# A change to a kernel

A Trainium2 kernel in Tile. Each change is traced through the code before it is run; then its result is given, and at the end why.

## The inputs

From the reference program:

~~~python
D_MODEL = 1024
BATCH = 1
SEQ = 1024
DEPTH = 2
DEC_BATCH = 8
DEC_SEQ = 1
PAST_LEN = 8192
PAGE_SIZE = 128
N_MIXERS = 2
N_RET_LAYERS = (DEPTH + 1) // 2
N_MLP_LAYERS = DEPTH // 2
RET_HEADS = 4
RET_DK = D_MODEL // RET_HEADS
RET_DV = 2 * RET_DK
RET_QKW = RET_HEADS * RET_DK
RET_VW = RET_HEADS * RET_DV
RET_CHUNK = 128
ROPE_BASE = 10000.0
MLP_WIDTH = 2 * D_MODEL
MLP_GROUPS = 8
MLP_GW = MLP_WIDTH // MLP_GROUPS
MLP_CHUNK = 128
ALPHA = (2 * DEPTH) ** 0.25
BETA = (8 * DEPTH) ** -0.25
LN_EPS = 1e-5
kernel_name = 'retnet_gmlp_interleaved_step'
_first_inputs = setup_inputs
_narrow_inputs = setup_inputs
~~~

The reference program's inputs, by name, type and shape:

~~~text
x_prompt: float32 [1, 1024, 1024]
x_sample: float32 [8, 1, 1024]
state_ret: float32 [1, 8, 4, 256, 512]
ln_gain: float32 [2, 1024]
ln_bias: float32 [2, 1024]
w_in_ret: float32 [1, 1024, 6144]
gn_gain_ret: float32 [1, 2048]
w_out_ret: float32 [1, 2048, 1024]
w_in_mlp: float32 [1, 1024, 6144]
ln_gain_mlp: float32 [1, 2048]
ln_bias_mlp: float32 [1, 2048]
w_spatial: float32 [1, 8, 128, 128]
b_spatial: float32 [1, 8, 128]
w_out_mlp: float32 [1, 2048, 1024]
~~~

## The kernel

This version passes the check below. Parts that the changes do not touch are left out, as marked.

~~~python
import math
from contextlib import ExitStack
import numpy as np
import concourse.bass as bass
import concourse.tile as tile
from concourse import mybir
from concourse._compat import with_exitstack
from concourse.masks import make_identity
F32 = mybir.dt.float32
F32R = mybir.dt.float32r
AF = mybir.ActivationFunctionType
ALU = mybir.AluOpType
PSUM = bass.MemoryType.PSUM
DRAM = bass.MemoryType.DRAM
D = 1024
SEQ = 1024
NB = 8
T = SEQ + NB
H = 4
DV = 512
KT = 8
TB = SEQ // 128
CH = 256
NCH = SEQ // CH
GR = 8
MW = 2048
PAST = 8192
ALPHA = 4.0 ** 0.25
EPS = 1e-5
CW = 344
# ... lines 31 to 33 left out
def retnet_gmlp_step(ctx: ExitStack, tc: tile.TileContext, a, o):
    nc = tc.nc
    act, dve, pool, pe, sp = nc.scalar, nc.vector, nc.gpsimd, nc.tensor, nc.sync
    ctx.enter_context(tc.manual_schedule())
    const = ctx.enter_context(tc.tile_pool(name="const", bufs=1))
    xp = ctx.enter_context(tc.tile_pool(name="xp", bufs=2))
    big = ctx.enter_context(tc.tile_pool(name="big", bufs=NSLOT))
    small = ctx.enter_context(tc.tile_pool(name="small", bufs=2))
    psp = ctx.enter_context(tc.tile_pool(name="psp", bufs=8, space=PSUM))
    dram = ctx.enter_context(tc.tile_pool(name="dram", bufs=1, space=DRAM))
    def S(name, shape=(128, T), dt=F32):
        return big.tile(list(shape), dt, tag="s", name=name)
    def PS(name):
        return psp.tile([128, 512], F32, tag="ps", name=name)
    def f(ap):
        return ap.bitcast(F32)
    def mm(out, lhs, rhs, start, stop):
        pe.matmul(out, lhs, rhs, start=start, stop=stop)
# ... lines 52 to 55 left out
    ident = const.tile([128, 128], F32, name="ident")
# ... lines 57 to 65 left out
    xd = const.tile([128, KT, 16], F32R, name="xd")
    yd = const.tile([128, 16, 16], F32R, name="yd")
    gd = const.tile([128, 16, NB], F32, name="gd")
    kd_dec = const.tile([128, H, 2, NB], F32, name="kd_dec")
# ... lines 70 to 73 left out
    qk_s = [dram.tile([128, 4, SEQ], F32, name=f"qk_s{h}") for h in range(H)]
    v_s = [dram.tile([128, TB, DV], F32, name=f"v_s{h}") for h in range(H)]
    g_s = [dram.tile([128, 4, SEQ], F32, name=f"g_s{h}") for h in range(H)]
    vd_s = [dram.tile([NB, DV], F32, name=f"vd_s{h}") for h in range(H)]
    x1_s = dram.tile([TB, 128, D], F32, name="x1_s")
    x1d_s = dram.tile([NB, D], F32, name="x1d_s")
    gv_s = [dram.tile([128, TB, 256], F32, name=f"gv_s{g}") for g in range(GR)]
    y_s = [dram.tile([128, 4, SEQ], F32, name=f"y_s{q}") for q in range(4)]
    raw, W = {}, {}
    NP = a["w"].shape[0]
    def wload(p):
        if p >= NP or p in raw:
# ... lines 86 to 120 stand in the diff
        hh, ll = W[p][half]
        return hh[:, k * cols:(k + 1) * cols], ll[:, k * cols:(k + 1) * cols]
    def fm_piece(p, xh, xl, evac, kt_outer=False, per_group=None):
        def one(ps, kt, blk, c):
            wh, wl = wk(p, kt, 4, 256)
            wh, wl = wh[:, blk * 128:blk * 128 + 128], wl[:, blk * 128:blk * 128 + 128]
            sl = slice(c * CW, (c + 1) * CW)
            mm3(ps[:, :CW], wh, wl, xh[:, kt, sl], xl[:, kt, sl], kt == 0, kt == KT - 1)
        if kt_outer:
            pss = {(c, b): PS(f"fm{p}_{c}_{b}") for c in range(3) for b in range(2)}
# ... lines 131 to 149 left out
    def tm_piece(p, xh, xl, xdec, evac, evac_dec, order=None, hook=None):
# ... lines 151 to 160 left out
        ps = PS(f"tmd{p}")
        for kt in range(KT):
            wh, wl = wk(p, kt, 4, 256)
# ... lines 164 to 166 left out
    def dec_fold(ps, n, name):
        t16 = small.tile([16, 512], F32, tag="t16", bufs=1, name=f"t16{name}")
        t8 = small.tile([NB, 512], F32, tag="t8", bufs=1, name=f"t8{name}")
        r8 = small.tile([NB, 512], F32, tag="r8", bufs=1, name=f"r8{name}")
        act.copy(t16[:, :n], ps[:16, :n])
        sp.dma_start(t8[:, :n], t16[8:16, :n])
        dve.tensor_tensor(r8[:, :n], t16[:8, :n], t8[:, :n], ALU.add)
        return r8
    def rstd_of(var, eps, np_, n, name):
        t = small.tile([128, 8], F32, tag="rs_t", name=f"rst{name}")
        r = small.tile([128, 8], F32, tag="rs_r", name=f"rsr{name}")
        if isinstance(eps, float):
            dve.tensor_scalar(t[:np_, :n], var, eps, None, ALU.add)
        else:
            dve.tensor_tensor(t[:np_, :n], var, eps, ALU.add)
        pool.tensor_tensor(r[:np_, :n], t[:np_, :n], mhalf[:np_, :n], ALU.pow)
# ... lines 183 to 214 stand in the diff
    def rotary(p, h, is_k):
        st = {}
        def evac(c, p1, p2):
            if c == 0:
                st["o"] = (S(f"ro{p}_0"), S(f"ro{p}_1"))
            o1, o2 = st["o"]
            tmp = S(f"rt{p}_{c}", (128, 2, CW))
            sl = slice(c * CW, (c + 1) * CW)
            dve.tensor_tensor(o1[:, sl], p1[:, :CW], cos[:, sl], ALU.mult)
            dve.tensor_tensor(tmp[:, 1], p1[:, :CW], sin[:, sl], ALU.mult)
            dve.tensor_tensor(tmp[:, 0], p2[:, :CW], sin[:, sl], ALU.mult)
            dve.tensor_tensor(o2[:, sl], p2[:, :CW], cos[:, sl], ALU.mult)
            pool.tensor_tensor(o1[:, sl], o1[:, sl], tmp[:, 0], ALU.subtract)
# ... lines 228 to 242 stand in the diff
        def evac(i, ps):
            if i % 4 == 0:
                st["t"] = S(f"v{p}_{i}", (128, 4, 256))
            t = st["t"]
            act.activation(t[:, i % 4, :], ps[:, :256], AF.Copy, scale=gneg[:, 2 * h + i % 2:2 * h + i % 2 + 1])
            if i % 4 == 3:
                sp.dma_start(v_s[h][:, i - 3:i + 1, part * 256:(part + 1) * 256], t)
        def dec(ps):
            r = dec_fold(ps, 256, f"v{p}")
            sp.dma_start(vd_s[h][:, part * 256:(part + 1) * 256], r[:, :256])
        return evac, dec
    def g_evac(p, h, part):
        st = {}
        def evac(c, p1, p2):
            if c == 0:
                st["t"] = (S(f"g{p}_0"), S(f"g{p}_1"))
            sl = slice(c * CW, (c + 1) * CW)
            for b, ps in enumerate((p1, p2)):
                t = st["t"][b]
                act.activation(t[:, sl], ps[:, :CW], AF.Silu)
                if c == 2:
# ... lines 264 to 303 stand in the diff
        y = small.tile([128, 4, NB], F32, tag="ydf", name=f"ydf{h}")
        for e in range(4):
            eb = 4 * h + e
# ... lines 307 to 354 stand in the diff
        if n >= NS:
            return
        h, c = divmod(n, NCH)
        r = R[n]
        r["qk"] = S(f"qk{n}", (128, 4, CH))
        r["v"] = S(f"vv{n}", (128, 2, DV))
        r["g"] = S(f"gg{n}", (128, 4, CH))
        sp.dma_start(r["qk"], qk_s[h][:, :, c * CH:(c + 1) * CH])
        sp.dma_start(r["v"], v_s[h][:, 2 * c:2 * c + 2, :])
        sp.dma_start(r["g"], g_s[h][:, :, c * CH:(c + 1) * CH])
    def r_split(n):
        if n >= NS:
            return
        r = R[n]
        for k in ("qk", "v"):
            hh = S(f"{k}h{n}", (128, 1024), F32R)
            ll = S(f"{k}l{n}", (128, 1024), F32R)
            src = r[k].rearrange("p a b -> p (a b)")
            act.copy(hh, src)
            pool.tensor_tensor(ll, src, f(hh), ALU.subtract)
            r[k + "h"], r[k + "l"] = hh, ll
    def r_pre(n):
# ... lines 377 to 379 left out
        ps = PS(f"kt{n}")
        for jb in range(2):
            for d in range(2):
                pe.transpose(ps[:, jb * 256 + d * 128:jb * 256 + (d + 1) * 128],
                             r["qk"][:, 2 + d, jb * 128:(jb + 1) * 128], ident)
        kd = S(f"kd{n}", (128, 2, 512), F32R)
        act.copy(kd[:, 0, :], ps)
        dve.tensor_tensor(kd[:, 1, :], ps, f(kd[:, 0, :]), ALU.subtract)
        r["kd"] = kd
        sc = PS(f"sc{n}")
        hh, ll = r["qkh"], r["qkl"]
        for jb in range(2):
            for d in range(2):
                ks = slice((2 + d) * CH + jb * 128, (2 + d) * CH + (jb + 1) * 128)
# ... lines 394 to 400 stand in the diff
        r["p"] = phl
    Tst = {}
    def r_state(n):
        h, c = divmod(n, NCH)
        r = R[n]
        kd, vh, vl = r["kd"], r["vh"], r["vl"]
        g256 = GAMMA[h] ** CH
        pss = []
        for d in range(2):
            ps = PS(f"st{n}_{d}")
# ... lines 411 to 422 left out
        if c < NCH - 1:
            sh = S(f"sh{n}", (128, 2, DV), F32R)
            sl = S(f"sl{n}", (128, 2, DV), F32R)
# ... lines 426 to 432 left out
    def r_inner(n):
        r = R[n]
        c = n % NCH
        r["o"] = [PS(f"o{n}_{ib}") for ib in range(2)]
        phl, vh, vl = r["p"], r["vh"], r["vl"]
        for ib in range(2):
            for jb in range(ib + 1):
                cs = slice(jb * CH + ib * 128, jb * CH + (ib + 1) * 128)
                vs = slice(jb * DV, (jb + 1) * DV)
                mm3(r["o"][ib], phl[:, 0, cs], phl[:, 1, cs], vh[:, vs], vl[:, vs], jb == 0, c == 0 and jb == ib)
    def r_cross(n):
        r = R[n]
        if n % NCH == 0:
            return
        sh, sl = r["s"]
        for ib in range(2):
            for d in range(2):
                qs = slice(d * CH + ib * 128, d * CH + (ib + 1) * 128)
                mm3(r["o"][ib], r["qkh"][:, qs], r["qkl"][:, qs], sh[:, d, :], sl[:, d, :], False, d == 1)
    def r_norm(n):
        h, c = divmod(n, NCH)
        r = R[n]
        st = small.tile([128, 2, 6], F32, tag="st", name=f"st{n}")
        mv = small.tile([128, 2, 2], F32, tag="mv", name=f"mv{n}")
        for ib in range(2):
            dve.bn_stats(st[:, ib, :], r["o"][ib])
            dve.bn_aggr(mv[:, ib, :], st[:, ib, :])
        rs = rstd_of(mv[:, :, 1], epsg[:, 2 * h:2 * h + 2], 128, 2, f"n{n}")
        nb = small.tile([128, 2], F32, tag="nb", name=f"nb{n}")
        dve.scalar_tensor_tensor(nb, mv[:, :, 0], -1.0, rs[:, 0:2], ALU.mult, ALU.mult)
        on = S(f"on{n}", (128, 2, DV))
        for ib in range(2):
            act.activation(on[:, ib, :], r["o"][ib], AF.Identity, bias=nb[:, ib:ib + 1], scale=rs[:, ib:ib + 1])
        r["on"] = on
    def r_y(n):
# ... lines 468 to 470 left out
        r = R[n]
        on = r["on"]
        for ep in range(2):
            ps = PS(f"y{n}_{ep}")
            for e in range(2):
                for ib in range(2):
                    pe.transpose(ps[:, e * CH + ib * 128:e * CH + (ib + 1) * 128],
                                 on[:, ib, (2 * ep + e) * 128:(2 * ep + e + 1) * 128], ident)
            for e in range(2):
                eb = 4 * h + 2 * ep + e
# ... lines 481 to 592 stand in the diff
                pe.transpose(ps[:, k * 128:(k + 1) * 128], t[:, (half * 4 + k) * 128:(half * 4 + k + 1) * 128], ident)
            sl = slice(tb * 128, (tb + 1) * 128)
            k4 = slice(half * 4, half * 4 + 4)
# ... lines 596 to 615 stand in the diff
        if tb == 4:
            wload(33)
        if tb >= 4:
# ... lines 619 to 625 stand in the diff
        def evac(i, ps):
            if i % 4 == 0:
                st["t"] = S(f"gv{g}_{i}", (128, 4, 256))
            t = st["t"]
            act.activation(t[:, i % 4, :], ps[:, :256], AF.Gelu)
            dve.bn_stats(vst[:, i, g, :], t[:, i % 4, :])
            if i % 4 == 3:
                sp.dma_start(gv_s[g][:, i - 3:i + 1, :], t)
        def dec(ps):
            r = dec_fold(ps, 256, f"gv{g}")
            act.activation(vd[g // 4][:, (g % 4) * 256:(g % 4 + 1) * 256], r[:, :256], AF.Gelu)
        return evac, dec
    p = 32
    for g in range(GR):
        ev, dec = gv_evac(g)
# ... lines 641 to 647 stand in the diff
    for tb in range(TB):
# ... lines 649 to 675 stand in the diff
        act.copy(mdT[:, 8 * i:8 * i + 8, :], ps[:, :8 * NB].rearrange("p (k t) -> p k t", k=8))
    y1d = const.tile([128, 16, 16], F32R, name="y1d")
    G = [dict() for _ in range(GR + 2)]
    def s_load(g):
        if g >= GR:
            return
        G[g]["v"] = []
        for half in range(2):
            t = S(f"lv{g}_{half}", (128, 4, 256))
            sp.dma_start(t, gv_s[g][:, half * 4:half * 4 + 4, :])
            G[g]["v"].append(t)
        gbw = S(f"gbw{g}", (128, 640))
        gt, bt, wr = gbw[:, 0:256], gbw[:, 256:512], gbw[:, 512:640]
# ... lines 689 to 691 left out
        G[g].update(gt=gt, bt=bt, wr=wr)
    def s_prep(g, part):
# ... lines 694 to 696 left out
        if part == 0:
            wr = q["wr"]
# ... lines 699 to 706 left out
        half, sub = divmod(part, 2)
# ... lines 708 to 712 left out
        if sub == 1:
            hh = S(f"vh{g}_{half}", (128, 4, 256), F32R)
            ll = S(f"vl{g}_{half}", (128, 4, 256), F32R)
# ... lines 716 to 718 left out
    def s_mix(g):
        q = G[g]
        wh, wl = q["w"]
        q["m"] = []
        for half in range(2):
            hh, ll = q["vhl"][half]
            t = S(f"mx{g}_{half}", (128, 4, 256))
            for c in range(2):
                ps = PS(f"mx{g}_{half}_{c}")
                mm3(ps, wh, wl, hh[:, 2 * c:2 * c + 2, :], ll[:, 2 * c:2 * c + 2, :], True, True)
                act.activation(t[:, 2 * c:2 * c + 2, :], ps.rearrange("p (a b) -> p a b", a=2), AF.Identity,
                               bias=bsp[:, g:g + 1])
            q["m"].append(t)
    def s_y(g, blk):
        q = G[g]
        fb = 2 * g + blk
        ug = q["u"][blk]
        for half in range(2):
# ... lines 737 to 746 stand in the diff
        dve.tensor_tensor(t, mdT[:, fb, :], ug[:, SEQ:T], ALU.mult)
        dve.tensor_copy(y1d[:, fb, 0:8], t)
        dve.tensor_tensor(y1d[:, fb, 8:16], t, f(y1d[:, fb, 0:8]), ALU.subtract)
    def ug_evac(g, func, key):
        def evac(c, p1, p2):
            if c == 0:
                G[g][key] = (S(f"{key}{g}_0"), S(f"{key}{g}_1"))
            sl = slice(c * CW, (c + 1) * CW)
# ... lines 755 to 766 stand in the diff
                    s_load(1)
            else:
                if i == 0:
                    s_load(g + 1)
                if i == 3:
                    s_y(g - 1, 0)
                if i == 5:
                    s_y(g - 1, 1)
                    G[g - 1].clear()
# ... lines 776 to 800 stand in the diff
    xs = np.asarray(inp["x_sample"]).reshape(NB, D)
    xt = np.concatenate([x, xs], axis=0).T.reshape(KT, 128, T)
    def w_in(w):
        n = w.shape[1] // 256
        return w.reshape(2, 4, 128, n, 256).transpose(3, 0, 2, 1, 4).reshape(n, 2, 128, 1024)
    def w_out(w):
        return w.reshape(4, 2, 2, 128, 2, 512).transpose(0, 4, 1, 3, 2, 5).reshape(8, 2, 128, 1024)
    a0 = w_in(np.asarray(inp["w_in_ret"])[0])
    q, k, v, g = a0[0:4], a0[4:8], a0[8:16], a0[16:24]
    order = []
# ... lines 811 to 821 left out
    half = 128
# ... lines 823 to 857 left out
~~~

## The check

Each version is built for the chip and then run in the instruction-level simulator with its race detector on. The run must end, and the outputs must be finite and agree with the reference within bounds. A version can fail by a data race, a semaphore race, a deadlock, NaN or inf, wrong values, a read of memory that it has not written, or a refusal by the build. The simulator fills memory that was never written with NaN and refuses most reads of bytes that still belong to an earlier tile. Tile gives a tile its slot at its first write; tiles of one tag take their slots in the order in which the code first writes them, while other ready work may be reordered; a deadlock over slots is found when the kernel is built.

## Change 1, to the kernel above

~~~diff
--- before.py
+++ after.py
@@ -86,35 +86,44 @@
             return
         raw[p] = []
         for half in range(2):
-            t = S(f"wr{p}_{half}", (128, 1024))
-            sp.dma_start(t, a["w"][p, half])
-            raw[p].append(t)
-    def wsplit(p, part):
+            wload_half(p, half)
+    def wload_half(p, half, cuts=1):
+        t = S(f"wr{p}_{half}", (128, 1024))
+        n = 1024 // cuts
+        for i in range(cuts):
+            sp.dma_start(t[:, i * n:(i + 1) * n], a["w"][p, half][:, i * n:(i + 1) * n])
+        raw.setdefault(p, []).append(t)
+    def wsplit(p, part, cuts=1):
         if p >= NP:
             return
         half, lo = divmod(part, 2)
         if part == 0:
             W[p] = []
         src = raw[p][half]
+        n = 1024 // cuts
         if lo == 0:
             t = S(f"wh{p}_{half}", (128, 1024), F32R)
-            act.copy(t, src)
             W[p].append([t])
         else:
             t = S(f"wl{p}_{half}", (128, 1024), F32R)
-            dve.tensor_tensor(t, src, f(W[p][half][0]), ALU.subtract)
             W[p][half].append(t)
-    bg = []
-    def drain(n=1):
-        for _ in range(n):
-            if bg:
-                bg.pop(0)()
-    def stream_step(p, g, nxt=True):
-        if not nxt:
-            return
-        if g == 0:
+        for i in range(cuts):
+            cs = slice(i * n, (i + 1) * n)
+            if lo == 0:
+                act.copy(t[:, cs], src[:, cs])
+            else:
+                dve.tensor_tensor(t[:, cs], src[:, cs], f(W[p][half][0][:, cs]), ALU.subtract)
+    HOLD_LOAD, HOLD_SPLIT = (24, 25, 31, 32, 33, 63), (24, 31, 32, 63)
+    later = []
+    def run_later():
+        todo, later[:] = later[:], []
+        for fn in todo:
+            fn()
+    def stream_step(p, g):
+        run_later()
+        if g == 0 and p + 2 not in HOLD_LOAD:
             wload(p + 2)
-        if 1 <= g <= 4:
+        if 1 <= g <= 4 and p + 1 not in HOLD_SPLIT:
             wsplit(p + 1, g - 1)
     def wk(p, kt, n_kt_half, cols):
         half, k = divmod(kt, n_kt_half)
@@ -183,32 +192,47 @@
         return r
     xh = xp.tile([128, KT, T], F32R, tag="x", name="xh")
     xl = xp.tile([128, KT, T], F32R, tag="x", name="xl")
-    wload(0)
     xr = {}
     def xload(kt):
         xr[kt] = S(f"xr{kt}")
         sp.dma_start(xr[kt], a["xT"][kt])
-    for kt in range(3):
-        xload(kt)
+    wload_half(0, 0, 4)
+    xload(0)
+    xload(1)
+    wload_half(0, 1)
+    for part in range(2):
+        wsplit(0, part, 4)
     cos, sin = S("cos"), S("sin")
-    for part in range(4):
-        wsplit(0, part)
     def xsplit(kt):
-        if kt + 3 < KT:
-            xload(kt + 3)
-        act.copy(xh[:, kt, :], xr[kt])
-        (dve if kt % 2 == 0 else pool).tensor_tensor(xl[:, kt, :], xr[kt], f(xh[:, kt, :]), ALU.subtract)
+        if kt == 0:
+            xload(2)
+            xload(3)
+        if kt + 4 < KT:
+            xload(kt + 4)
+        cuts = 3 if kt == 0 else 1
+        n = T // cuts
+        eng = dve if kt % 2 == 0 or kt == 1 else pool
+        for i in range(cuts):
+            cs = slice(i * n, (i + 1) * n)
+            act.copy(xh[:, kt, cs], xr[kt][:, cs])
+            eng.tensor_tensor(xl[:, kt, cs], xr[kt][:, cs], f(xh[:, kt, cs]), ALU.subtract)
+        if kt == 1:
+            wsplit(0, 2)
+            wsplit(0, 3)
         if kt == 3:
+            wload(1)
             sp.dma_start(cos, a["cos"])
             sp.dma_start(sin, a["sin"])
-        if kt == 5:
-            wload(1)
             sp.dma_start(gneg, a["gneg"])
             sp.dma_start(epsg, a["epsg"])
             sp.dma_start(gng, a["gng"])
             sp.dma_start(bsp, a["bsp"])
             sp.dma_start(w00, a["ws"][:, 0, 0].partition_broadcast(NB))
             sp.dma_start(b00, a["bsr"][:, 0].partition_broadcast(NB))
+            wload(2)
+        if kt == 7:
+            for part in range(4):
+                wsplit(1, part)
     qza = S("qza", (128, H, 2, 128), F32R)
     pool.memset(f(qza), 0.0)
     qz = {h: qza[:, h] for h in range(H)}
@@ -228,15 +252,17 @@
             pool.tensor_tensor(o2[:, sl], o2[:, sl], tmp[:, 1], ALU.add)
             if c < 2:
                 return
-            for b, t in enumerate((o1, o2)):
-                sp.dma_start(qk_s[h][:, 2 * is_k + b, :], t[:, :SEQ])
-                td = t[:, SEQ:T]
-                if is_k:
-                    act.mul(kd_dec[:, h, b, :], td, 1.0 / 16.0)
-                else:
-                    z = qz[h]
-                    act.copy(z[:, b, 0:120:17], td)
-                    dve.tensor_tensor(z[:, b, 8:128:17], td, f(z[:, b, 0:120:17]), ALU.subtract)
+            def dec():
+                for b, t in enumerate((o1, o2)):
+                    sp.dma_start(qk_s[h][:, 2 * is_k + b, :], t[:, :SEQ])
+                    td = t[:, SEQ:T]
+                    if is_k:
+                        pool.tensor_scalar(kd_dec[:, h, b, :], td, 1.0 / 16.0, None, ALU.mult)
+                    else:
+                        z = qz[h]
+                        dve.tensor_copy(z[:, b, 0:120:17], td)
+                        dve.tensor_tensor(z[:, b, 8:128:17], td, f(z[:, b, 0:120:17]), ALU.subtract)
+            later.append(lambda: later.append(dec))
         return evac
     def v_evac(p, h, part):
         st = {}
@@ -264,40 +290,68 @@
                     sp.dma_start(g_s[h][:, 2 * part + b, :], t[:, :SEQ])
                     act.copy(gd[:, 4 * h + 2 * part + b, :], t[:, SEQ:T])
         return evac
-    dec_ps, vbc = {}, {}
-    s0t = {}
-    def dec_load(h, b):
+    dec_ps, vbc, U = {}, {}, {}
+    NU = H * NB
+    def dec_load(n):
+        if n >= NU:
+            return
+        h, b = divmod(n, NB)
         if b % 2 == 0:
-            vbc[h, b // 2] = S(f"vbc{h}_{b}", (128, 2, DV))
-            sp.dma_start(vbc[h, b // 2], vd_s[h][b:b + 2, :].partition_broadcast(128))
-        s0t[h, b] = S(f"s0_{h}_{b}", (128, 2, DV))
-        sp.dma_start(s0t[h, b], a["state"][b, h].rearrange("(d p) e -> p d e", p=128))
-    def dec_unit(h, b):
-        s = s0t.pop((h, b))
-        t = S(f"dt{h}_{b}", (128, 2, DV))
-        vb = vbc[h, b // 2][:, b % 2, :]
+            vbc[n // 2] = S(f"vbc{n}", (128, 2, DV))
+            sp.dma_start(vbc[n // 2], vd_s[h][b:b + 2, :].partition_broadcast(128))
+        U[n] = {"s": S(f"s0_{n}", (128, 2, DV))}
+        sp.dma_start(U[n]["s"], a["state"][b, h].rearrange("(d p) e -> p d e", p=128))
+    def dec_update(n):
+        if n >= NU:
+            return
+        h, b = divmod(n, NB)
+        s = U[n]["s"]
+        t = S(f"dt{n}", (128, 2, DV))
+        vb = vbc[n // 2][:, b % 2, :]
         for d in range(2):
             act.activation(t[:, d, :], vb, AF.Copy, scale=kd_dec[:, h, d, b:b + 1])
         dve.scalar_tensor_tensor(s, s, GAMMA[h], t, ALU.mult, ALU.add)
         sp.dma_start(o["rs"][b, h].rearrange("(d p) e -> p d e", p=128), s)
-        sh = S(f"dh{h}_{b}", (128, 2, DV), F32R)
-        sl = S(f"dl{h}_{b}", (128, 2, DV), F32R)
+    def dec_split(n):
+        if not 0 <= n < NU:
+            return
+        s = U[n]["s"]
+        sh = S(f"dh{n}", (128, 2, DV), F32R)
+        sl = S(f"dl{n}", (128, 2, DV), F32R)
         act.copy(sh, s)
         pool.tensor_tensor(sl, s, f(sh), ALU.subtract)
+        U[n]["hl"] = (sh, sl)
+    def dec_mm(n):
+        if not 0 <= n < NU:
+            return
+        h, b = divmod(n, NB)
+        sh, sl = U.pop(n)["hl"]
         if b == 0:
             dec_ps[h] = PS(f"dps{h}")
         for d in range(2):
             z = qz[h][:, d, b * 16:(b + 1) * 16]
             mm(dec_ps[h][:16, :], z, sh[:, d, :], b == 0 and d == 0, False)
             mm(dec_ps[h][:16, :], z, sl[:, d, :], False, b == NB - 1 and d == 1)
-    def dec_finish(h):
+        if b == NB - 1:
+            dec_norm(h)
+    def dec_step(n):
+        dec_load(n + 3)
+        dec_split(n - 1)
+        dec_update(n)
+        dec_mm(n - 2)
+    dec_r = {}
+    def dec_norm(h):
         r = dec_fold(dec_ps[h], DV, f"o{h}")
         st = small.tile([128, 2, 6], F32, tag="st", name=f"dst{h}")
         mv = small.tile([128, 2, 2], F32, tag="mv", name=f"dmv{h}")
-        dve.bn_stats(st[:NB, 0, :], r)
-        dve.bn_aggr(mv[:NB, 0, :], st[:NB, 0, :])
-        rs = rstd_of(mv[:NB, 0, 1:2], EPS, NB, 1, f"d{h}")
-        dve.tensor_scalar(r, r, mv[:NB, 0, 0:1], rs[:NB, 0:1], ALU.subtract, ALU.mult)
+        def norm():
+            dve.bn_stats(st[:NB, 0, :], r)
+            dve.bn_aggr(mv[:NB, 0, :], st[:NB, 0, :])
+            rs = rstd_of(mv[:NB, 0, 1:2], EPS, NB, 1, f"d{h}")
+            dve.tensor_scalar(r, r, mv[:NB, 0, 0:1], rs[:NB, 0:1], ALU.subtract, ALU.mult)
+        later.append(norm)
+        later.append(lambda: later.append(lambda: dec_y(h, r)))
+    def dec_y(h, r):
         ps = PS(f"dyt{h}")
         for e in range(4):
             pe.transpose(ps[:, e * NB:(e + 1) * NB], r[:, e * 128:(e + 1) * 128], ident[:NB, :NB])
@@ -307,48 +361,9 @@
             dve.scalar_tensor_tensor(y[:, e, :], ps[:, e * NB:(e + 1) * NB], gng[:, eb:eb + 1], gd[:, eb, :],
                                      ALU.mult, ALU.mult)
         e4 = slice(4 * h, 4 * h + 4)
-        act.copy(yd[:, e4, 0:8], y)
+        dve.tensor_copy(yd[:, e4, 0:8], y)
         dve.tensor_tensor(yd[:, e4, 8:16], y, f(yd[:, e4, 0:8]), ALU.subtract)
-    p = 0
-    for h in range(H):
-        for which in range(2):
-            if p == 0:
-                fm_piece(p, xh, xl, rotary(p, h, which), kt_outer=True, per_group=xsplit)
-                dve.tensor_copy(xd[:, :, 0:8], f(xh[:, :, SEQ:T]))
-                dve.tensor_copy(xd[:, :, 8:16], f(xl[:, :, SEQ:T]))
-                wload(2)
-                for part in range(4):
-                    wsplit(1, part)
-            else:
-                fm_piece(p, xh, xl, rotary(p, h, which))
-            p += 1
-        for part in range(2):
-            ev, dec = v_evac(p, h, part)
-            tm_piece(p, xh, xl, xd, ev, dec)
-            p += 1
-    for h in range(H):
-        units = list(range(NB))
-        for part in range(2):
-            def hook(g, h=h, part=part):
-                if part == 0 and g == 0:
-                    dec_load(h, 0)
-                    if h:
-                        dec_finish(h - 1)
-                if g in (1, 2, 3, 5):
-                    b = part * 4 + (1, 2, 3, 5).index(g)
-                    if b + 1 < NB:
-                        dec_load(h, b + 1)
-                    dec_unit(h, b)
-            if p == 23:
-                break_stream = True
-            fm_piece(p, xh, xl, g_evac(p, h, part), per_group=hook)
-            p += 1
-    dec_finish(H - 1)
-    mask = S("mask", (128, 2, CH))
-    pool.memset(mask, 1.0)
-    pool.affine_select(out=mask, in_=mask, pattern=[[-128, 2], [1, CH]], compare_op=ALU.is_ge,
-                       fill=0.0, base=0, channel_multiplier=-1)
-    yT = [xp.tile([128, KT, T], F32, tag="x", name=f"yT{i}") for i in range(2)]
+    yT, RC = [], {}
     NS = H * NCH
     R = [dict() for _ in range(NS + 3)]
     def r_load(n):
@@ -394,7 +409,7 @@
                 qs = slice(d * CH, (d + 1) * CH)
                 mm3(sc[:, jb * CH:(jb + 1) * CH], hh[:, ks], ll[:, ks], hh[:, qs], ll[:, qs], d == 0, d == 1)
         pt = S(f"p{n}", (128, 512))
-        dve.tensor_tensor(pt, sc, mask.rearrange("p a b -> p (a b)"), ALU.mult)
+        dve.tensor_tensor(pt, sc, RC["mask"].rearrange("p a b -> p (a b)"), ALU.mult)
         phl = S(f"phl{n}", (128, 2, 512), F32R)
         act.copy(phl[:, 0, :], pt)
         pool.tensor_tensor(phl[:, 1, :], pt, f(phl[:, 0, :]), ALU.subtract)
@@ -481,112 +496,162 @@
                 dve.scalar_tensor_tensor(yT[eb // 8][:, eb % 8, c * CH:(c + 1) * CH], ps[:, e * CH:(e + 1) * CH],
                                          gng[:, eb:eb + 1], r["g"][:, 2 * ep + e, :], ALU.mult, ALU.mult)
         r.clear()
-    r_load(0)
-    r_split(0)
-    r_load(1)
-    r_split(1)
-    r_pre(0)
-    r_load(2)
-    for n in range(NS):
-        r_pre(n + 1)
-        r_state(n)
-        r_inner(n)
-        r_y(n - 1)
-        r_cross(n)
-        r_norm(n)
-        r_split(n + 2)
-        r_load(n + 3)
-    r_y(NS - 1)
-    def out_proj(p0, ysrc, ydec, xres, xdres, layer, fin, fin_dec, tail, split_done=False):
-        pre = []
-        gain = bias = None
-        yhl = {}
-        def ysplit(q, t2):
+    class OutProj:
+        def __init__(self, p0, ysrc, yload, ydec, xres, xdres, layer):
+            self.p0, self.ysrc, self.yload, self.ydec = p0, ysrc, yload, ydec
+            self.xres, self.xdres, self.layer = xres, xdres, layer
+            self.pre, self.yhl, self.dps, self.L = {}, {}, [], {}
+        def ysplit(self, q, t2):
             if q > 3:
                 return
-            src = ysrc(q, t2)
-            hh = S(f"yh{p0}_{q}_{t2}", (128, 4, 256), F32R)
-            ll = S(f"yl{p0}_{q}_{t2}", (128, 4, 256), F32R)
+            src = self.ysrc(q, t2)
+            hh = S(f"yh{self.p0}_{q}_{t2}", (128, 4, 256), F32R)
+            ll = S(f"yl{self.p0}_{q}_{t2}", (128, 4, 256), F32R)
             act.copy(hh, src)
             (pool if t2 % 2 else dve).tensor_tensor(ll, src, f(hh), ALU.subtract)
-            yhl[q, t2] = (hh, ll)
-        for t2 in range(4):
-            ysplit(0, t2)
-        for tb in range(TB):
-            t = S(f"pre{p0}_{tb}", (128, D))
-            sp.dma_start(t, xres[tb * 128:(tb + 1) * 128, :])
-            pre.append(t)
-        pred = S(f"pred{p0}", (NB, D))
-        sp.dma_start(pred, xdres)
-        dps = [PS(f"pd{p0}_{n}") for n in range(2)]
-        def group(q, n, tb):
-            pp = p0 + 2 * q + n
+            self.yhl[q, t2] = (hh, ll)
+        def pre_load(self, tb):
+            if tb < TB:
+                t = self.pre[tb] = S(f"pre{self.p0}_{tb}", (128, D))
+                sp.dma_start(t, self.xres[tb * 128:(tb + 1) * 128, :])
+            elif tb == TB:
+                t = self.pre[tb] = S(f"pred{self.p0}", (NB, D))
+                sp.dma_start(t, self.xdres)
+        def group(self, q, n, tb):
+            pp = self.p0 + 2 * q + n
             ps = PS(f"op{pp}_{tb}")
-            hh, ll = yhl[q, tb // 2]
+            hh, ll = self.yhl[q, tb // 2]
             sl = slice((tb % 2) * 128, (tb % 2) * 128 + 128)
             for k in range(4):
                 wh, wl = wk(pp, k, 2, 512)
                 mm3(ps, hh[:, k, sl], ll[:, k, sl], wh, wl, k == 0, k == 3)
-            dst = pre[tb][:, n * 512:(n + 1) * 512]
+            dst = self.pre[tb][:, n * 512:(n + 1) * 512]
             if q == 0:
                 dve.scalar_tensor_tensor(dst, dst, ALPHA, ps, ALU.mult, ALU.add)
             else:
                 dve.tensor_tensor(dst, dst, ps, ALU.add)
-        def dec_group(q, n):
-            pp = p0 + 2 * q + n
+        def dec_group(self, q, n):
+            pp = self.p0 + 2 * q + n
             for k in range(4):
                 wh, wl = wk(pp, k, 2, 512)
-                lhs = ydec[:, 4 * q + k, :]
-                mm(dps[n][:16, :], lhs, wh, q == 0 and k == 0, False)
-                mm(dps[n][:16, :], lhs, wl, False, q == 3 and k == 3)
-        for q in range(3):
-            for n in range(2):
-                for tb in range(TB):
-                    stream_step(p0 + 2 * q + n, tb)
-                    group(q, n, tb)
-                    if n == 1 and tb % 2 == 1:
-                        ysplit(q + 1, tb // 2)
-                dec_group(q, n)
-        pl = p0 + 6
-        for part in range(4):
-            wsplit(pl + 1, part)
-        gain, bias = S(f"lng{p0}", (128, D)), S(f"lnb{p0}", (128, D))
-        sp.dma_start(gain, a["lng"][layer].partition_broadcast(128))
-        sp.dma_start(bias, a["lnb"][layer].partition_broadcast(128))
-        for n in range(2):
-            dec_group(3, n)
-        for n in range(2):
-            r = dec_fold(dps[n], 512, f"pd{p0}_{n}")
-            dve.scalar_tensor_tensor(pred[:, n * 512:(n + 1) * 512], pred[:, n * 512:(n + 1) * 512], ALPHA, r,
-                                     ALU.mult, ALU.add)
-        def ln(t, np_, name, deferred):
-            st = small.tile([128, 2, 6], F32, tag="st", name=f"lst{name}")
-            mv = small.tile([128, 2, 2], F32, tag="mv", name=f"lmv{name}")
+                lhs = self.ydec[:, 4 * q + k, :]
+                mm(self.dps[n][:16, :], lhs, wh, q == 0 and k == 0, False)
+                mm(self.dps[n][:16, :], lhs, wl, False, q == 3 and k == 3)
+        def dec_pre(self, n):
+            r = dec_fold(self.dps[n], 512, f"pd{self.p0}_{n}")
+            dst = self.pre[TB][:, n * 512:(n + 1) * 512]
+            dve.scalar_tensor_tensor(dst, dst, ALPHA, r, ALU.mult, ALU.add)
+        def stats(self, tb):
+            np_ = NB if tb == TB else 128
+            t = self.pre[tb]
+            st = small.tile([128, 2, 6], F32, tag="st", name=f"lst{self.p0}_{tb}")
+            mv = small.tile([128, 2, 2], F32, tag="mv", name=f"lmv{self.p0}_{tb}")
             for i in range(2):
                 dve.bn_stats(st[:np_, i, :], t[:, i * 512:(i + 1) * 512])
             dve.bn_aggr(mv[:np_, 0, :], st[:np_, :, :])
-            rs = rstd_of(mv[:np_, 0, 1:2], EPS, np_, 1, f"l{name}")
-            nb = small.tile([128, 2], F32, tag="nb", name=f"lnb{name}")
+            self.L[tb] = (mv, rstd_of(mv[:np_, 0, 1:2], EPS, np_, 1, f"l{self.p0}_{tb}"), np_)
+        def norm(self, tb, cuts=1):
+            mv, rs, np_ = self.L[tb]
+            t = self.pre[tb]
+            nb = small.tile([128, 2], F32, tag="nb", name=f"lnb{self.p0}_{tb}")
             dve.scalar_tensor_tensor(nb[:np_, 0:1], mv[:np_, 0, 0:1], -1.0, rs[:np_, 0:1], ALU.mult, ALU.mult)
-            act.activation(t, t, AF.Identity, bias=nb[:np_, 0:1], scale=rs[:np_, 0:1])
-            dve.tensor_tensor(t, t, gain[:np_, :], ALU.mult)
-            pool.tensor_tensor(t, t, bias[:np_, :], ALU.add)
-        for tb in range(TB):
-            for n in range(2):
-                group(3, n, tb)
-            if tb == 0:
-                ln(pred, NB, f"{p0}d", False)
-                fin_dec(pred)
-            ln(pre[tb], 128, f"{p0}_{tb}", False)
-            tail(tb)
-            fin(tb, pre[tb])
-    x1 = {}
+            n = D // cuts
+            for i in range(cuts):
+                cs = slice(i * n, (i + 1) * n)
+                act.activation(t[:, cs], t[:, cs], AF.Identity, bias=nb[:np_, 0:1], scale=rs[:np_, 0:1])
+        def affine(self, tb):
+            np_ = self.L[tb][2]
+            t, gain, bias = self.pre[tb], self.gain[:np_], self.bias[:np_]
+            a_, b_ = slice(0, 512), slice(512, 1024)
+            pool.tensor_tensor(t[:, a_], t[:, a_], gain[:, a_], ALU.mult)
+            dve.tensor_tensor(t[:, b_], t[:, b_], gain[:, b_], ALU.mult)
+            pool.tensor_tensor(t, t, bias, ALU.add)
+        def affine_last(self, tb, store):
+            t, gain, bias = self.pre[tb], self.gain, self.bias
+            for i in range(2):
+                cs = slice(i * 512, (i + 1) * 512)
+                dve.tensor_tensor(t[:, cs], t[:, cs], gain[:, cs], ALU.mult)
+                dve.tensor_tensor(t[:, cs], t[:, cs], bias[:, cs], ALU.add)
+                store(cs)
+        def run(self, fin, extra, last, early=None):
+            p0 = self.p0
+            self.dps = [PS(f"pd{p0}_{n}") for n in range(2)]
+            for q in range(3):
+                for n in range(2):
+                    for tb in range(TB):
+                        stream_step(p0 + 2 * q + n, tb)
+                        if q == 0 and n == 0:
+                            self.pre_load(tb + 2)
+                        if n == 1 and q < 3:
+                            if tb == 0:
+                                self.yload(q + 1, 0)
+                            if tb % 2 == 0 and tb < 6:
+                                self.yload(q + 1, tb // 2 + 1)
+                        if early:
+                            early(q, n, tb)
+                        self.group(q, n, tb)
+                        if n == 1 and tb % 2 == 1:
+                            self.ysplit(q + 1, tb // 2)
+                    self.dec_group(q, n)
+                    if q == 2 and n == 0:
+                        wload(p0 + 7)
+            self.gain, self.bias = S(f"lng{p0}", (128, D)), S(f"lnb{p0}", (128, D))
+            sp.dma_start(self.gain, a["lng"][self.layer].partition_broadcast(128))
+            sp.dma_start(self.bias, a["lnb"][self.layer].partition_broadcast(128))
+            self.group(3, 0, 0)
+            wsplit(p0 + 7, 0)
+            wsplit(p0 + 7, 1)
+            self.group(3, 0, 1)
+            wsplit(p0 + 7, 2)
+            wsplit(p0 + 7, 3)
+            for tb in range(TB):
+                run_later()
+                if tb + 2 < TB:
+                    self.group(3, 0, tb + 2)
+                extra(tb)
+                self.group(3, 1, tb)
+                self.stats(tb)
+                if tb:
+                    self.affine(tb - 1)
+                    fin(tb - 1, self.pre[tb - 1])
+                self.norm(tb, 2 if last and tb == TB - 1 else 1)
+                if tb == 1:
+                    for n in range(2):
+                        self.dec_group(3, n)
+                    self.dec_pre(0)
+                if tb == 2:
+                    self.dec_pre(1)
+                if tb == 3:
+                    self.stats(TB)
+                    self.norm(TB)
+                if tb == 4:
+                    self.affine(TB)
+                    fin(TB, self.pre[TB])
+            if last:
+                self.affine_last(TB - 1, lambda cs: fin(TB - 1, self.pre[TB - 1], cs))
+            else:
+                self.affine(TB - 1)
+                fin(TB - 1, self.pre[TB - 1])
+    x1 = {"pend": []}
     x1d = const.tile([128, KT, 16], F32R, name="x1d")
     def fin_b(tb, t):
-        sp.dma_start(x1_s[tb], t)
-        x1["pend"] = x1.get("pend", []) + [(tb, t)]
+        sp.dma_start(x1_s[tb] if tb < TB else x1d_s, t)
+        x1["pend"].append((tb, t))
     def x1_transpose():
         tb, t = x1["pend"].pop(0)
+        if "h" not in x1:
+            x1["h"] = xp.tile([128, KT, T], F32R, tag="x", name="x1h")
+            x1["l"] = xp.tile([128, KT, T], F32R, tag="x", name="x1l")
+        if tb == TB:
+            ps = PS("xtd")
+            for k in range(KT):
+                pe.transpose(ps[:, k * NB:(k + 1) * NB], t[:, k * 128:(k + 1) * 128], ident[:NB, :NB])
+            pk = ps[:, :KT * NB].rearrange("p (k t) -> p k t", k=KT)
+            act.copy(x1["h"][:, :, SEQ:T], pk)
+            dve.tensor_tensor(x1["l"][:, :, SEQ:T], pk, f(x1["h"][:, :, SEQ:T]), ALU.subtract)
+            dve.tensor_copy(x1d[:, :, 0:8], f(x1["h"][:, :, SEQ:T]))
+            dve.tensor_copy(x1d[:, :, 8:16], f(x1["l"][:, :, SEQ:T]))
+            return
         for half in range(2):
             ps = PS(f"xt{tb}_{half}")
             for k in range(4):
@@ -596,20 +661,10 @@
             p4 = ps.rearrange("p (k t) -> p k t", k=4)
             act.copy(x1["h"][:, k4, sl], p4)
             dve.tensor_tensor(x1["l"][:, k4, sl], p4, f(x1["h"][:, k4, sl]), ALU.subtract)
-    def fin_dec_b(t):
-        sp.dma_start(x1d_s, t)
-        x1["h"] = xp.tile([128, KT, T], F32R, tag="x", name="x1h")
-        x1["l"] = xp.tile([128, KT, T], F32R, tag="x", name="x1l")
-        ps = PS("xtd")
-        for k in range(KT):
-            pe.transpose(ps[:, k * NB:(k + 1) * NB], t[:, k * 128:(k + 1) * 128], ident[:NB, :NB])
-        pk = ps[:, :KT * NB].rearrange("p (k t) -> p k t", k=KT)
-        act.copy(x1["h"][:, :, SEQ:T], pk)
-        dve.tensor_tensor(x1["l"][:, :, SEQ:T], pk, f(x1["h"][:, :, SEQ:T]), ALU.subtract)
-        dve.tensor_copy(x1d[:, :, 0:8], f(x1["h"][:, :, SEQ:T]))
-        dve.tensor_copy(x1d[:, :, 8:16], f(x1["l"][:, :, SEQ:T]))
-    def tail_b(tb):
-        if tb >= 2:
+    def extra_b(tb):
+        if tb >= 3:
+            x1_transpose()
+        if tb == 6:
             x1_transpose()
         if tb == 3:
             wload(32)
@@ -619,7 +674,72 @@
             wsplit(32, tb - 4)
     def ysrc_b(q, t2):
         return yT[q // 2][:, (q % 2) * 4:(q % 2) * 4 + 4, t2 * 256:(t2 + 1) * 256]
-    out_proj(24, ysrc_b, yd, a["x"], a["xs"], 0, fin_b, fin_dec_b, tail_b)
+    outb = OutProj(24, ysrc_b, lambda q, t2: None, yd, a["x"], a["xs"], 0)
+    p = 0
+    for h in range(H):
+        for which in range(2):
+            if p == 0:
+                fm_piece(p, xh, xl, rotary(p, h, which), kt_outer=True, per_group=xsplit)
+                dve.tensor_copy(xd[:, :, 0:8], f(xh[:, :, SEQ:T]))
+                dve.tensor_copy(xd[:, :, 8:16], f(xl[:, :, SEQ:T]))
+            else:
+                fm_piece(p, xh, xl, rotary(p, h, which))
+            p += 1
+        for part in range(2):
+            ev, dec = v_evac(p, h, part)
+            tm_piece(p, xh, xl, xd, ev, dec)
+            p += 1
+    for n in range(3):
+        dec_load(n)
+    for h in range(H):
+        for part in range(2):
+            def hook(g, h=h, part=part):
+                if g in (1, 2, 4, 5):
+                    dec_step((2 * h + part) * 4 + (1, 2, 4, 5).index(g))
+                if h == H - 1 and part == 1:
+                    if g == 3:
+                        r_load(0)
+                    if g == 4:
+                        r_load(1)
+                    if g == 5:
+                        r_split(0)
+            fm_piece(p, xh, xl, g_evac(p, h, part), per_group=hook)
+            p += 1
+    yT.extend(xp.tile([128, KT, T], F32, tag="x", name=f"yT{i}") for i in range(2))
+    mask = RC["mask"] = S("mask", (128, 2, CH))
+    pool.memset(mask, 1.0)
+    pool.affine_select(out=mask, in_=mask, pattern=[[-128, 2], [1, CH]], compare_op=ALU.is_ge,
+                       fill=0.0, base=0, channel_multiplier=-1)
+    r_split(1)
+    dec_step(NU)
+    r_pre(0)
+    r_load(2)
+    for n in range(NS):
+        if n == 1:
+            dec_step(NU + 1)
+        if n >= 2:
+            run_later()
+        r_pre(n + 1)
+        r_split(n + 2)
+        r_state(n)
+        r_inner(n)
+        r_y(n - 1)
+        r_cross(n)
+        r_norm(n)
+        r_load(n + 3)
+        if n == NS - 5:
+            wload(24)
+        if n == NS - 4:
+            wload(25)
+        if n >= NS - 4:
+            wsplit(24, n - NS + 4)
+        if n == NS - 1:
+            for t2 in range(4):
+                outb.ysplit(0, t2)
+            outb.pre_load(0)
+            outb.pre_load(1)
+    r_y(NS - 1)
+    outb.run(fin_b, extra_b, False)
     vd = [S(f"vd{i}", (NB, 1024)) for i in range(2)]
     def gv_evac(g):
         st = {}
@@ -641,7 +761,7 @@
         hook = None
         if g == 0:
             def hook(i):
-                if x1["pend"] and i in (2, 4):
+                if x1["pend"] and i in (0, 1, 3):
                     x1_transpose()
         tm_piece(p, x1["h"], x1["l"], x1d, ev, dec, hook=hook)
         p += 1
@@ -649,27 +769,38 @@
         dve.bn_aggr(vmv[:, tb, :], vst[:, tb, :, :])
     rs = rstd_of(vmv[:, :, 1], EPS, 128, 8, "v")
     dve.tensor_copy(vrs, rs)
-    dst = small.tile([128, 4, 6], F32, tag="dst4", name="vdst")
-    dmv = small.tile([128, 2, 2], F32, tag="mv", name="vdmv")
-    for i in range(4):
-        dve.bn_stats(dst[:NB, i, :], vd[i // 2][:, (i % 2) * 512:(i % 2 + 1) * 512])
-    dve.bn_aggr(dmv[:NB, 0, :], dst[:NB, :, :])
-    drs = rstd_of(dmv[:NB, 0, 1:2], EPS, NB, 1, "vd")
-    def vdec(i):
+    VD = {}
+    def vd_stats():
+        dst = small.tile([128, 4, 6], F32, tag="dst4", bufs=1, name="vdst")
+        dmv = small.tile([128, 2, 2], F32, tag="dmv4", bufs=1, name="vdmv")
+        for i in range(4):
+            dve.bn_stats(dst[:NB, i, :], vd[i // 2][:, (i % 2) * 512:(i % 2 + 1) * 512])
+        dve.bn_aggr(dmv[:NB, 0, :], dst[:NB, :, :])
+        VD["m"] = dmv
+        drs = rstd_of(dmv[:NB, 0, 1:2], EPS, NB, 1, "vd")
+        VD["r"] = small.tile([128, 8], F32, tag="drs4", bufs=1, name="vdrs")
+        dve.tensor_copy(VD["r"][:NB, 0:1], drs[:NB, 0:1])
+    def vd_load(i):
         gb = S(f"vdg{i}", (NB, 1024))
         bb = S(f"vdb{i}", (NB, 1024))
         sl = slice(i * 1024, (i + 1) * 1024)
         sp.dma_start(gb, a["mlng"][0, sl].partition_broadcast(NB))
         sp.dma_start(bb, a["mlnb"][0, sl].partition_broadcast(NB))
+        VD[i] = (gb, bb)
+    def vd_norm(i):
+        gb, bb = VD[i]
+        sl = slice(i * 1024, (i + 1) * 1024)
         t = vd[i]
-        dve.scalar_tensor_tensor(t, t, dmv[:NB, 0, 0:1], gb, ALU.subtract, ALU.mult)
-        dve.scalar_tensor_tensor(t, t, drs[:NB, 0:1], bb, ALU.mult, ALU.add)
+        dve.scalar_tensor_tensor(t, t, VD["m"][:NB, 0, 0:1], gb, ALU.subtract, ALU.mult)
+        dve.scalar_tensor_tensor(t, t, VD["r"][:NB, 0:1], bb, ALU.mult, ALU.add)
         sp.dma_start(o["mv"][:, sl], t)
-        m = S(f"md{i}", (NB, 1024))
+        m = VD["d", i] = S(f"md{i}", (NB, 1024))
         for g in range(4):
             cs = slice(g * 256, (g + 1) * 256)
             gg = 4 * i + g
             dve.tensor_scalar(m[:, cs], t[:, cs], w00[:, gg:gg + 1], b00[:, gg:gg + 1], ALU.mult, ALU.add)
+    def vd_tr(i):
+        m = VD["d", i]
         ps = PS(f"md{i}")
         for k in range(8):
             pe.transpose(ps[:, k * NB:(k + 1) * NB], m[:, k * 128:(k + 1) * 128], ident[:NB, :NB])
@@ -737,10 +868,9 @@
             ps = PS(f"yt{g}_{blk}_{half}")
             for k in range(4):
                 pe.transpose(ps[:, k * 128:(k + 1) * 128], q["m"][half][:, k, blk * 128:(blk + 1) * 128], ident)
-            y = S(f"y{g}_{blk}_{half}", (128, 512)) if half == 0 else q["yt"]
-            q["yt"] = y
             if half == 0:
-                y = q["yt"] = S(f"yy{g}_{blk}", (128, 1024))
+                q["yt"] = S(f"yy{g}_{blk}", (128, 1024))
+            y = q["yt"]
             dve.tensor_tensor(y[:, half * 512:(half + 1) * 512], ps, ug[:, half * 512:(half + 1) * 512], ALU.mult)
         sp.dma_start(y_s[fb // 4][:, fb % 4, :], q["yt"])
         t = small.tile([128, NB], F32, tag="ydt", name=f"ydt{fb}")
@@ -755,12 +885,17 @@
             for b, ps in enumerate((p1, p2)):
                 act.activation(G[g][key][b][:, sl], ps[:, :CW], func)
         return evac
+    YC = {}
+    def yload_c(q, t2):
+        if q > 3:
+            return
+        t = YC[q, t2] = S(f"ly{q}_{t2}", (128, 4, 256))
+        sp.dma_start(t, y_s[q][:, :, t2 * 256:(t2 + 1) * 256])
+    outc = OutProj(56, lambda q, t2: YC.pop((q, t2)), yload_c, y1d, x1_s.rearrange("t p d -> (t p) d"), x1d_s, 1)
     s_load(0)
     for g in range(GR):
         def hook_u(i, g=g):
             if g == 0:
-                if i in (1, 2):
-                    vdec(i - 1)
                 if 2 <= i <= 5:
                     s_prep(0, i - 2)
                 if i == 5:
@@ -776,25 +911,41 @@
         def hook_g(i, g=g):
             if i == 0:
                 s_mix(g)
-            if i >= 2:
-                s_prep(g + 1, i - 2)
+            if g == 0:
+                if i == 0:
+                    vd_load(0)
+                    vd_load(1)
+                if i == 1:
+                    vd_stats()
+                if i in (3, 4):
+                    vd_norm(i - 3)
+            if g < GR - 1:
+                if i >= 2:
+                    s_prep(g + 1, i - 2)
+            else:
+                if i in (0, 2):
+                    yload_c(0, i)
+                    yload_c(0, i + 1)
+                if i in (1, 3):
+                    outc.ysplit(0, i - 1)
+                    outc.ysplit(0, i)
+                if i == 4:
+                    outc.pre_load(0)
+                    outc.pre_load(1)
+            if g == 0 and i == 5:
+                vd_tr(0)
+                vd_tr(1)
         fm_piece(40 + 2 * g, x1["h"], x1["l"], ug_evac(g, AF.Gelu, "u"), per_group=hook_u)
         fm_piece(41 + 2 * g, x1["h"], x1["l"], ug_evac(g, AF.Silu, "s"), per_group=hook_g)
         for b in range(2):
             u, s_ = G[g]["u"][b], G[g]["s"][b]
             pool.tensor_tensor(u, u, s_, ALU.mult)
-    s_y(GR - 1, 0)
-    s_y(GR - 1, 1)
-    G[GR - 1].clear()
-    def ysrc_c(q, t2):
-        t = S(f"ly{q}_{t2}", (128, 4, 256))
-        sp.dma_start(t, y_s[q][:, :, t2 * 256:(t2 + 1) * 256])
-        return t
-    def fin_c(tb, t):
-        sp.dma_start(o["yp"][tb * 128:(tb + 1) * 128, :], t)
-    def fin_dec_c(t):
-        sp.dma_start(o["ys"], t)
-    out_proj(56, ysrc_c, y1d, x1_s.rearrange("t p d -> (t p) d"), x1d_s, 1, fin_c, fin_dec_c, lambda tb: None)
+    def last_y(q, n, tb):
+        if q == 0 and n == 0 and tb in (2, 4):
+            s_y(GR - 1, tb // 2 - 1)
+    def fin_c(tb, t, cs=slice(0, D)):
+        sp.dma_start(o["ys"] if tb == TB else o["yp"][tb * 128:(tb + 1) * 128, cs], t[:, cs] if tb < TB else t)
+    outc.run(fin_c, lambda tb: None, True, last_y)
 def _arrays(inp):
     c = np.ascontiguousarray
     x = np.asarray(inp["x_prompt"]).reshape(SEQ, D)
~~~

### Trace

**Step 1, the diff in order.**
- Weights: `wload_half` and `wsplit` gain `cuts`. `stream_step` loses `nxt` and gains `HOLD_LOAD`, `HOLD_SPLIT` and `run_later`. Tag "s".
- Prologue: loads of w0, x, cos, sin and the small constants are reordered.
- `rotary`: the sample part is deferred through `later`; `kd_dec` moves to Pool, `qz` to Vector.
- Decode: `dec_load/update/split/mm/norm/y` become a pipeline over 32 units.
- Retention: `r_split(n+2)` moves earlier; `mask` goes through `RC`; w24 and w25 load inside the loop.
- `OutProj` replaces `out_proj`; `extra_b` and `x1_transpose` cover tb 8.
- `vdec` and the inline statistics before it become four functions; new small tags `dmv4`, `drs4`.
- `s_y(7)` moves into the last projection, with `yload_c` ahead.

**Step 2, does every weight piece load and split once, before use?** Piece 0 gets both halves by `wload_half`. `wsplit(0, 0..1)` comes early and `wsplit(0, 2..3)` at kt=1, before kt=4 reads half 1. Piece 1 loads at kt=3 and splits at kt=7; piece 2 loads at kt=3.
Pieces 24 and 25: `n == NS - 5` is 11 and `n == NS - 4` is 12; splits of 24 run at n=12..15. Piece 25 splits in `stream_step(24, 1..4)`. Piece 31 loads after q=2, n=0 and splits around `group(3,0,1)`. Pieces 32 and 33 load at tb=3 and tb=4 of `extra_b`. In the second projection 56 and 57 come from the stream and 63 by `wload(p0 + 7)`. The calls inside `fm_piece` and `tm_piece` are left out. The table is complete.

**Step 3, do the three cuts cover x?** T = 1032 and 1032/3 = 344. Four cuts of 1024 give 256 each. Both exact.

**Step 4, can the deferred rotary writes arrive late?** `later.append(lambda: later.append(dec))` fires two `run_later` calls on. The last rotary is p=13; the first decode matmul is in p≥16. `td` is SBUF and `kd_dec` is SBUF, so Pool may write it: the Trainium skill's GPSIMD page bars only PSUM. `z[:, b, 0:120:17]` has 8 columns, matching NB. Each closure holds its own `o1, o2`.

**Step 5, decode pipeline.** `dec_step(0)`: load 3, update 0, the rest return. `dec_step(9)`: load 12, split 8, update 9, mm 7, then `dec_norm(0)`, inside p=18. `dec_y(0)` needs `gd` rows 0..3, written by p=16 and 17: present. The last: `dec_step(32)` does split 31 and mm 30; `dec_step(33)` at n=1 does mm 31. Then norm runs at n=2 and `dec_y(3)` at n=3.
`r8` has bufs=1 and stays live between fold and `dec_y`; is another fold between? The next is eight units later, or in the projection. None intervenes. `dst`/`dmv` are requested early but first written in `norm`, where they take their slots.
`dec_ps[1]` starts at step 10, after the step-9 fold. One extra PSUM bank stays held; with kt, sc, two st and two o banks that is 7 of 8 in the loop.

**Step 6, are "s" slots enough in retention?** NSLOT is left out. A live count by code order at n=13, inside `r_split(15)`, when the last tile is written: mask 1; running state 1, if it is one tile (left out); g, on of 12: 2; R13 g, qkh, qkl, vh, vl, kd, phl: 7, plus its s pair: 2; R14: 7; R15 qk, v, g and four halves: 7; raw24 2, raw25 2, one W24 tile 1. Total 32. At `r_state(13)` v15 and kd13 are gone and sh, sl arrive: 32 again. At n=12, with c=0, the sum is lower; at n=14 no split remains.

**Step 7, what can NSLOT be?** A slot is 1032·4 = 4128 bytes; xp is 2·33024 = 66048. The SBUF page gives about 208 KiB = 212992 usable. With 32 slots: 132096 + 66048 = 198144. Left: about 14,800. Known small: three fold tiles 6144; ident 512, xd 512, yd 1024, gd 512, kd_dec 256, y1d 1024, x1d 512: 4352. Left-out statistics and constants likely add 2 to 3 KiB, and the small tags come on top. So whether 32 slots fit turns on the small tags; 33 do not. `dst4` going to bufs=1 saves 96 bytes while `dmv4` and `drs4` add two small tiles, so growth is about nil. If NSLOT is below 32, the build might find a cycle at n=13; the count by code order alone does not show one. This remains open and is the main risk.

**Step 8, other slot peaks.** Decode mid-run: weights 11, qza 1, g output 2, s 5, hl 4, vbc 3: 26. Last projection, q=0, n=1, tb=4: pre 9, W 8, raw 3, y halves 8, one prefetched load: 29. q=0, n=0, tb=4 with `s_y(7,1)`: pre 7, W 8, raw 2, halves 8, u 1, mx 2, yy 1: 29. hook_g at g=0, i=3: weights 10, u/s/mx 6, group-1 tiles about 5, vd 2, gb/bb 4, md 1: at most 28. All below the n=13 peak.

**Step 9, early reads of yT.** `outb.ysplit(0, t2)` at n=15 precedes `r_y(15)`. It reads yT[0] rows 0..3, head 0; `r_y(15)` writes eb 12..15 in yT[1]. Disjoint. `yT` first writes come after the last read of xh in p=23.

**Step 10, x1 order.** pend fills 0,1,2,3,8,4,5,6,7. Pops: tb=3,4,5 take 0,1,2; tb=6 takes 3 and 8; tb=7 takes 4, appended at tb=5. The hook at i=0,1,3 takes 5,6,7, all before block 5 if blocks go in order (left out). The first pop allocates x1h and x1l, after all yT splits in q≤2. Tile 8 fills x1d before piece 32.

**Step 11, OutProj arithmetic.** q=3: `group(3,0,·)` runs two ahead; both halves are in before `stats(tb)`. mv and rs of tb last from `stats` to `norm`, with `affine(tb-1)` touching neither; bufs=2 holds. `dec_group(3)` at tb=1 closes dps; `dec_pre(0)`, `dec_pre(1)`, `stats(8)` follow in order. `affine` covers 0:512 and 512:1024, then bias. `affine_last` stores each half after its add.

**Step 12, gMLP tail.** `yload_c(0, ·)` in g=7 reads y_s[0], written by groups 0 and 1. y_s[3] gets rows 2,3 at q=0; it is read at q=2, n=1. y1d rows 14, 15 are written at q=0 and read at q=3. `vd_tr` at hook_g(0), i=5, precedes `s_y(0,0)`, the first reader of mdT. `VD["r"]` is copied out of rs_r before reuse.

**Step 13, weighing.** No wrong value, race or unwritten read follows from the printed lines. The riskiest new access is the slot taken in `r_split(15)` at n=13, 32 live tiles by code order against an unseen NSLOT; the byte sum leaves 32 open, and fewer slots might give a build-time deadlock. The forecast is a pass, with deadlock second.

Verdict before the run: it passes the check (chance of passing: 68 in 100).

### Result

The version passed the check.

## Why change 1 passed

A near version read memory that it had not written, or went out of bounds:

~~~text
RuntimeError: Attempt to read data for sbuf tensor x1h_8572 (id: 867) accessed memory that's potentially conflicting with
  - yT0_5688 (line 708, id: 452)
~~~

From that version to this one:

~~~diff
--- before.py
+++ after.py
@@ -665,5 +665,5 @@
         if tb >= 3:
             x1_transpose()
-        if tb == 7:
+        if tb == 6:
             x1_transpose()
         if tb == 3:
@@ -762,5 +762,5 @@
         if g == 0:
             def hook(i):
-                if x1["pend"] and i in (1, 3):
+                if x1["pend"] and i in (0, 1, 3):
                     x1_transpose()
         tm_piece(p, x1["h"], x1["l"], x1d, ev, dec, hook=hook)
~~~

The easiest place to break is the hand-over of nine residual tiles into `x1["h"]` and `x1["l"]`. `fin_b` appends them in the order 0, 1, 2, 3, 8, 4, 5, 6, 7. In `extra_b`, `if tb >= 3:` pops five times and `if tb == 6:` once more, so 0, 1, 2, 3, 8 and 4 are done. Tiles 5, 6 and 7 remain, and `if x1["pend"] and i in (0, 1, 3):` pops exactly those three.

The near version also popped six in `extra_b`, with the additional pop at `tb == 7`, but its hook had only `i in (1, 3)`. Those eight pops leave tile 7, so columns 896 to 1023 of `x1h` and `x1l` are never written. The `xp` tag "x" has two slots, and `x1h` takes bytes that `yT0` held. The message names that pair: a read of `x1h` meets bytes still belonging to `yT0`. That the bytes are tile 7's columns is likely; the message gives no index. The rule that most reads of an earlier tile's bytes are refused comes from the stated check. The hook line is what prevents this. Moving the additional pop from tb 7 to tb 6 does not change the count; a version with that line alone was not run.

On a chip. No chip run of this version is shown, and a pass in the simulator leaves that open.

The trace in hindsight. The forecast was right. Step 10 decided it: it lists all nine tiles and gives 5, 6 and 7 to the three hook pops. Its claim that they land in time leans on the left-out body of `tm_piece`, and the result supports it.

Step 8's "one prefetched load" holds. In the second projection at q=0, n=1, tb=4, `stream_step` makes its last split before `self.yload` is called: three tiles have been loaded and `ysplit` has consumed two, which with 3 raw tiles gives 29. The fourth load comes after that split, the last read of one raw tile, so by code order the sum is again 29.

Steps 6 and 7 rested on an unseen NSLOT and a guess of 2 to 3 KiB for left-out tiles. The pass settles that the slots suffice and no build deadlock exists; it does not give NSLOT.

To carry over. When pops from a pending list are moved between a loop and a later hook, count appends against pops and match each popped tile to the columns it writes before they are read.
